# A change to a kernel

A Trainium2 kernel in raw Bass. Each change is traced through the code before it is run; then its result is given, and at the end why.

## The inputs

From the reference program:

~~~python
D_MODEL = 1024
BATCH = 1
SEQ = 512
DEPTH = 1
GRID_W = 64
CTX_LEN = 256
EPS = 1e-6
NA_HEADS = 8
HEAD_DIM = 64
NA_WIDTH = NA_HEADS * HEAD_DIM
NA_ROWS = 8
NA_COLS = 16
ROPE_THETA = 10000.0
SSD_HEADS = 8
SSD_HEAD_DIM = 64
SSD_WIDTH = SSD_HEADS * SSD_HEAD_DIM
SSD_GROUPS = 2
SSD_STATE = 128
SSD_CONV = 3
SSD_CHUNK = 128
GN = SSD_GROUPS * SSD_STATE
XBC_WIDTH = SSD_WIDTH + 2 * GN
MIX_WIDTH = NA_WIDTH + SSD_WIDTH
IN_WIDTH = 3 * NA_WIDTH + SSD_WIDTH + XBC_WIDTH + 2 * SSD_HEADS
D_FF = 2816
FFN_CONV = 3
N_MIXERS = 2
ATT_Q_HEADS = 16
ATT_KV_HEADS = 4
ATT_GROUP = ATT_Q_HEADS // ATT_KV_HEADS
ATT_HEAD_DIM = 64
WINDOW = 128
ATT_BLOCK = 128
REL_BUCKETS = 32
REL_MAX_DIST = 128
RET_HEADS = 4
RET_QK_DIM = D_MODEL // RET_HEADS
RET_V_DIM = 2 * RET_QK_DIM
RET_CHUNK = 128
ROPE_BASE = 10000.0
FFN_HIDDEN = -(-8 * D_MODEL // (3 * 256)) * 256
_drawn_inputs = setup_inputs
def setup_inputs(seed=0):
    out = dict(first_inputs(seed))
    for name, value in second_inputs(seed + 1).items():
        if name != "x":
            out[name + "_2"] = value
    return out
def setup_inputs(seed=0):
    import zlib
    import numpy as np
    out = dict(_drawn_inputs(seed))
    spreads = {}
    factors = {'ctx': 17.372,
     'rpb': 7.085,
     'ssd_conv_b': 8.0,
     'ssd_d': 8.0,
     'ffn_conv_b': 8.0,
     'att_sink_2': 8.0,
     'mix_norm_pre_2': 4.493,
     'mix_norm_post_2': 3.291,
     'ffn_norm_pre_2': 3.019,
     'ffn_norm_post_2': 4.415,
     'c_ctx': 5.075}
    for name, (base, spread) in spreads.items():
        noise = np.random.default_rng([zlib.crc32(name.encode()), seed]).standard_normal(out[name].shape)
        drawn = base * np.exp(spread * noise) if base else spread * noise
        out[name] = __import__('jax').numpy.asarray(drawn.astype(out[name].dtype))
    for name, factor in factors.items():
        out[name] = (out[name] * factor).astype(out[name].dtype)
    return out
~~~

## The kernel

This version passes the check below. Parts that the changes do not touch are left out, as marked.

~~~python
from contextlib import ExitStack
import concourse.bass as bass
import numpy as np
from concourse import mybir
ALU = mybir.AluOpType
ACT = mybir.ActivationFunctionType
F32 = mybir.dt.float32
F32R = mybir.dt.float32r
AX_X = mybir.AxisListType.X
P = 128
D = 1024
DC = D // P
S = 512
CTX = 256
ROWS = 8
# ... lines 16 to 18 left out
HEADS = 8
# ... lines 20 to 33 left out
VARIANT = [0, 1, 1, 2]
VAR_AT = [16, 8, 0]
# ... lines 36 to 44 left out
for _n, _w in [("ident", 128), ("trif", 128), ("trib", 128), ("ones", 128), ("mean", 128), ("mean512", 128), ("eps", 1), ("epseps", 1), ("sumtwo", 16)]:
# ... lines 46 to 50 left out
A_KT, A_KCT, A_X, A_XST, A_BT, A_CT, A_COS, A_SIN, A_TMP = 10752, 12800, 13824, 17920, 19968, 20992, 22016, 22528, 23040
# ... lines 52 to 54 left out
A_HIN, A_XW, A_STATE, A_XDT, A_CS, A_CB, A_E = 2048, [23040, 24576], 1024, 0, 10240, 14336, 22016
# ... lines 56 to 72 left out
def build(nc, T):
    es = ExitStack()
    with es:
# ... lines 76 to 79 left out
        ps = [es.enter_context(nc.psum_tensor(f"bank{i}", [P, 512], F32)) for i in range(8)]
# ... lines 81 to 107 left out
        def A(at, *dims):
            return view(arena, at, *dims)
# ... lines 110 to 113 left out
        ident, trif, trib, ones = con_("ident"), con_("trif"), con_("trib"), con_("ones")
# ... lines 115 to 126 left out
        dtok = view(small, 520, 6, 32)
        cscol = view(small, 712, 2, 48)
        tmp48 = view(small, 808, 2, 48)
        wend = view(small, 904, 2, 48)
# ... lines 131 to 154 left out
        low_chunks_read = sem("low_chunks_read")
        g_hi, g_split = sem("g_hi"), sem("g_split")
        out_done = sem("out_done")
        xrt_ps, xrt_out, prow_ps, prow_out = sem("xrt_ps"), sem("xrt_out"), sem("prow_ps"), sem("prow_out")
        o_done, o_sq, o_bias, o_root, o_inv, o_scaled = map(sem, ("o_done", "o_sq", "o_bias", "o_root", "o_inv", "o_scaled"))
        add_left, add_right, x_left, x_right, x_bias, x_root, x_inv, xn_left, xn_right = map(sem, (
            "add_left", "add_right", "x_left", "x_right", "x_bias", "x_root", "x_inv", "xn_left", "xn_right"))
        at1 = {n: sem(f"att1_{n}") for n in ("zero", "scores", "top", "nmax", "probs", "rinv", "norm", "ptr", "pt", "pv", "ohi", "olo")}
# ... lines 163 to 169 stand in the diff
        row_slot = [ada[:, 0:BLK], ada[:, BLK:], A(A_ACC1, BLK), A(A_ACC1 + BLK, BLK)]
        X, XR, HC = A(A_X, DC, S), A(A_XR, DC, S), A(A_HCTX, DC, CTX)
        row1, row2 = A(A_ROW1, 1024), A(A_ROW2, 1024)
        HID = A(A_HID, FC, S)
        q1, kT, kcT, vcT = view4(arena, A_QT, 4, 2, S), A(A_KT, 4, S), A(A_KCT, 4, CTX), A(A_VCT, 4, CTX)
        xsT, xscT, bT, bcT, cT, zT = (A(A_XST, 4, S), A(A_XSCT, 4, CTX), A(A_BT, 2, S), A(A_BCT, 2, CTX),
                                      A(A_CT, 2, S), A(A_ZT, 4, S))
        vkey, vctx, xtok, btok = A(A_VKEY, 8, 512), A(A_VCTX, 2, 512), A(A_XTOK, 6, 512), A(A_BTOK, 6, 256)
        cosT, sinT, tmp = A(A_COS, S), A(A_SIN, S), A(A_TMP, 4, 512)
# ... lines 179 to 188 left out
        def low_aside(pool, b):
            pool.wait_ge(hi_done, b + 1)
            for q in range(4):
                part = slice(q * 512, q * 512 + 512)
                last = nc.gpsimd.tensor_tensor(aside[b][1][:, part], w_raw[b % 2][:, part], aside[b][0][:, part], ALU.subtract)
# ... lines 194 to 208 left out
        def low(pool, b, off=0, used=None):
# ... lines 210 to 212 left out
            for q in range(4):
                part = slice(q * 512, q * 512 + 512)
                last = nc.gpsimd.tensor_tensor(w_lo[b % 2][:, part], w_raw[b % 2][:, part], w_hi[b % 2][:, part], ALU.subtract)
            last.then_inc(lo_done, 1)
        def chunk_products(b, ft, bank, k, first=0, final=DC - 1):
            hi, lo = (w[b % 2][:, :].rearrange("p (f k n) -> p f k n", f=2, k=DC) for w in (w_hi, w_lo))
            for m, (w, x) in enumerate(((hi, h_hi), (hi, h_lo), (lo, h_hi))):
# ... lines 220 to 242 left out
        def down_products(pe, b, off, gslot, bank_free=None):
            pe.wait_ge(lo_done, b + 1 + off)
            hi, lo = (w[b % 2][:, :].rearrange("p (k f n) -> p k f n", k=2, f=DC) for w in (w_hi, w_lo))
            def product(k, f):
                for m, (w, x) in enumerate(((hi, h_hi), (hi, h_lo), (lo, h_hi))):
# ... lines 248 to 264 left out
        def row_product(w, slot, k, t, h, start, stop):
            part, cols = slice(t * P, t * P + P), slice(512 * h, 512 * h + 512)
            for m, (x, n) in enumerate(((h_hi, 0), (h_lo, 0), (h_hi, 1))):
                last = nc.tensor.matmul(ps[2 * t + h][:, :], x[:, slot + k, part], w[n][:, k, cols], start=start and m == 0, stop=stop and m == 2)
# ... lines 269 to 287 left out
        def squares(act, r, c, src, buf, n=S, scale=1.0):
# ... lines 289 to 291 left out
            nc.scalar.activation(buf[:, k % 2, 0:n], src, ACT.Square, scale=scale).then_inc(sq_done, 1)
# ... lines 293 to 304 left out
        def mean(pe, r, buf, bank, n=S):
            pe.wait_ge(sq_used, 8 * r + 8)
            s = buf[:, 2, 0:n] if r != 1 else tmp[:, 3, 0:n]
            for t in range(n // P):
                last = nc.tensor.matmul(ps[bank][:, t:t + 1], s[:, t * P:(t + 1) * P], con_("mean")[:, 0:1], start=True, stop=True)
            last.then_inc(mean_done, 1)
        def mean_head(pe, r, buf, bank):
            pe.wait_ge(sq_used, 8 * r + 7)
            for t in range(4):
                nc.tensor.matmul(ps[bank][:, t:t + 1], buf[:, 2, t * P:(t + 1) * P], con_("mean")[:, 0:1], start=t == 0, stop=False)
        def mean_last(pe, r, buf, bank):
            pe.wait_ge(sq_done, 8 * r + 8)
            for t in range(4):
                last = nc.tensor.matmul(ps[bank][:, t:t + 1], buf[:, 1, t * P:(t + 1) * P], con_("mean")[:, 0:1], start=False, stop=t == 3)
# ... lines 319 to 323 left out
        def root(act, r, bank, n=S, eps="eps"):
# ... lines 325 to 329 left out
        def spread(pe, r, bank, n=S, of=None):
            if of is None:
                pe.wait_ge(scale_done, r + 1)
            col = rcol[r] if of is None else of
            for t in range(n // P):
                last = nc.tensor.matmul(ps[bank][:, t * P:(t + 1) * P], col[:, t:t + 1].to_broadcast([P, P]), ident, start=True, stop=True)
            return last
        def affine(act, m, gain, shift, xn, hb, aside=None, turned=None):
            for c in range(DC):
# ... lines 339 to 341 left out
                if c == 0 and m in (1, 2):
                    nc.scalar.activation(h_hi[:, c, :], src, ACT.Identity, bias=shift(c), scale=gain(c)).then_inc(aff_done, 1)
                    continue
                nc.scalar.activation(h_hi[:, c, :], src, ACT.Identity, bias=shift(c), scale=gain(c))
                if k >= 2:
                    act.wait_ge(h_low, k - 1)
                nc.scalar.activation(hb[:, c % 2, :], src, ACT.Identity, bias=shift(c),
                                     scale=gain(c)).then_inc(aff_done, 1)
                if c == 2 and aside:
                    aside()
        def normalise(dve, link, m, src, xn, hb, bank, gain, shift, aside=None):
            for c in range(DC + 1):
# ... lines 354 to 361 left out
                if c >= 1:
                    dve.wait_ge(aff_done, 8 * m + c)
                    nc.vector.tensor_tensor(h_lo[:, c - 1, :], hb[:, (c - 1) % 2, :], h_hi[:, c - 1, :],
                                            ALU.subtract).then_inc(h_low, 1)
# ... lines 366 to 398 left out
        NG = 16
        SCORE1, TURN1 = (4, 5, 6), (0, 1, 2, 3)
        prob1, pt1 = [A(at, 512) for at in A_PROB], [A(at, 4, 256) for at in A_PT]
        def attention1_pe(pe, turns):
# ... lines 403 to 410 left out
            def turn(G, odd):
# ... lines 412 to 417 left out
                for kb in range(4):
                    part = slice(kb * 128, (kb + 1) * 128)
                    last = nc.tensor.transpose(ps[TURN1[u % 4]][:, part], prob1[u % 4][:, part], ident)
                last.then_inc(s["ptr"], 1)
            def weigh(G):
                j, t = G // 4, G % 4
                pe.wait_ge(s["pt"], 2 * G + 2)
                if G:
                    pe.wait_ge(s["olo"], 2 * G)
                for kb in range(4):
                    for odd in range(2):
                        head, half = slice(128 * j + 64 * odd, 128 * j + 64 * odd + 64), slice(128 * odd, 128 * odd + 128)
# ... lines 430 to 442 left out
        def out1(G, odd):
            j, t = G // 4, G % 4
            rows, at = slice(64 * odd, 64 * odd + 64), 128 * odd
            hi, lo = (h[rows, j:j + 1, :].rearrange("p a (r t c) -> p (a t) r c", r=ROWS, t=4)[:, t] for h in (h_hi, h_lo))
            return hi, lo, ps[7][rows, at:at + 128].rearrange("p (r c) -> p r c", r=ROWS)
        def attention1_act(act, turns):
# ... lines 449 to 465 left out
            def out_high(G):
                act.wait_ge(s["pv"], G + 1)
                for odd in range(2):
                    hi, lo, src = out1(G, odd)
                    nc.scalar.activation(hi, src, ACT.Copy).then_inc(s["ohi"], 1)
# ... lines 471 to 480 left out
        def attention1_dve(dve, turns):
            s = at1
            def top(G, odd):
                j, t, u = G // 4, G % 4, 2 * G + odd
                local = ps[SCORE1[u % 3]][:, 0:256].rearrange("p (r c) -> p r c", r=ROWS)
                at, col = VAR_AT[VARIANT[t]], slice(u % 16, u % 16 + 1)
                dve.wait_ge(s["scores"], u + 1)
                nc.vector.tensor_tensor(local, local, mask[:, VARIANT[t]], ALU.add).then_inc(s["top"], 1)
                nc.vector.tensor_reduce(ctx_top[:, col], ps[SCORE1[u % 3]][:, 256:512], AX_X, ALU.min).then_inc(s["top"], 1)
                dve.wait_ge(s["top"], 2 * u + 2)
                nc.vector.tensor_tensor_reduce(out=local, in0=local, in1=bias_w[:, :, 2 * j + odd, at:at + 32], scale=-1.0,
                                               scalar=ctx_top[:, col], op0=ALU.add, op1=ALU.min,
                                               accum_out=neg_max[:, col]).then_inc(s["nmax"], 1)
# ... lines 494 to 497 left out
            def out_low(G):
                for odd in range(2):
                    dve.wait_ge(s["ohi"], 2 * G + odd + 1)
                    hi, lo, src = out1(G, odd)
                    nc.vector.tensor_tensor(lo, src, hi, ALU.subtract).then_inc(s["olo"], 1)
            for G in turns:
# ... lines 504 to 510 left out
                if G in (5, 7, 9, 11):
# ... lines 512 to 514 left out
                    part = slice(q * 512, q * 512 + 512)
# ... lines 516 to 524 left out
        NG = 16
# ... lines 526 to 530 left out
        def span2(G):
            g, t = G // 4, G % 4
            lo, hi = max(t - 1, 0), min(t + 1, 3) + 1
# ... lines 534 to 539 left out
        def attention2_pe(pe, ahead):
            s = at2
            def scores(G, hq):
                g, t, lo, hi = span2(G)
# ... lines 544 to 550 left out
            def turn(G, hq):
                g, t, lo, hi = span2(G)
# ... lines 553 to 557 left out
                for kb in range(hi - lo):
                    part = slice(kb * 128, (kb + 1) * 128)
                    last = nc.tensor.transpose(ps[hq][:, part], prob2[:, (4 * G + hq) % 8, part], ident)
                last.then_inc(s["ptr"], 1)
            def weigh(G):
                g, t, lo, hi = span2(G)
                pe.wait_ge(s["pt_act"], 3 * G + 3)
                pe.wait_ge(s["pt_dve"], G + 1)
                if G:
                    pe.wait_ge(s["olo"], G)
                for odd in range(2):
                    for kb in range(hi - lo):
                        last = nc.tensor.matmul(ps[7][64 * odd:64 * odd + 64, 0:256], vtok2[:, lo + kb, g, :],
                                                pt2[:, G % 2, kb, 256 * odd:256 * odd + 256], start=kb == 0, stop=kb == hi - lo - 1)
# ... lines 572 to 581 left out
            for G in range(1, NG + 2):
                if G == 4:
                    pe.wait_ge(tile_free, F_UP2)
                if 2 <= G < NG:
                    scores(G, 0)
                    scores(G, 1)
                if G == NG + 1:
                    pe.wait_ge(s["probs"], 4 * NG)
                    pe.wait_ge(lo_done, B_O + 1)
                    for half in O_AHEAD:
                        row_product(row_weights(B_O), 0, 0, *half, True, False)
                if G >= 2:
                    weigh(G - 2)
                if G < NG:
                    scores(G, 2)
                if 1 <= G <= NG:
                    for hq in range(4):
                        turn(G - 1, hq)
                if G < NG:
# ... lines 601 to 604 left out
        def attention2_act(act, ahead):
            s = at2
            def exp(G, hq):
                g, t, lo, hi = span2(G)
# ... lines 609 to 612 left out
                w = 128 * (hi - lo)
                nc.scalar.activation(prob2[:, u % 8, 0:w], ps[SCORE2[u % 3]][:, 0:w], ACT.Exp, scale=-1.0, bias=neg_max[:, u % 16:u % 16 + 1],
                                     accum_out=row_sum[:, u % 16:u % 16 + 1]).then_inc(s["probs"], 1)
            def copy(G, hq):
                g, t, lo, hi = span2(G)
# ... lines 618 to 621 left out
                n = hi - lo
# ... lines 623 to 627 left out
            def sink_exp(G, pair):
                two = pair_of(G, pair)
                act.wait_ge(s["sinkin"], 2 * G + pair + 1)
                nc.scalar.activation(sink_e[:, two], sink_in[:, two], ACT.Exp).then_inc(s["sinke"], 1)
# ... lines 632 to 642 left out
            for G in range(1, NG + 2):
                if G == 6:
                    high(act, B_O + 1)
                if 2 <= G < NG:
                    exp(G, 0)
                    exp(G, 1)
                if G < NG:
# ... lines 650 to 652 left out
                if 1 <= G <= NG:
                    copy(G - 1, 0)
                if G < NG:
                    exp(G, 2)
                if 1 <= G <= NG:
                    copy(G - 1, 1)
                    copy(G - 1, 2)
                if G < NG:
                    exp(G, 3)
                    sink_exp(G, 1)
        def attention2_dve(dve, link, ahead):
# ... lines 664 to 666 left out
            def top(G, hq):
                g, t, lo, hi = span2(G)
                u, w, off = 4 * G + hq, 128 * (hi - lo), (1 - (t - lo)) * 128
# ... lines 670 to 673 left out
                nc.vector.tensor_tensor_reduce(out=ps[SCORE2[u % 3]][:, 0:w], in0=ps[SCORE2[u % 3]][:, 0:w], in1=b2[:, g % 2, hq, off:off + w], scale=-1.0,
# ... lines 675 to 685 left out
            def out_low(G):
                dve.wait_ge(s["ohi"], G + 1)
                nc.vector.tensor_tensor(out2(G, h_lo), ps[7][:, 0:256].rearrange("p (a n) -> p a n", a=2), out2(G, h_hi), ALU.subtract)\
                    .then_inc(s["olo"], 1)
            def copy(G):
                g, t, lo, hi = span2(G)
                u, n = 4 * G + 3, hi - lo
# ... lines 693 to 712 left out
            for G in range(1, NG + 2):
                if 2 <= G < NG:
                    top(G, 0)
                if 2 <= G <= NG:
                    inverse(G - 1, 1)
                if 2 <= G < NG:
                    top(G, 1)
                    sink_input(G, 0)
                if G < NG:
# ... lines 722 to 724 left out
                if G < NG:
                    inverse(G, 0)
                if 1 <= G <= NG:
                    copy(G - 1)
                if G < NG:
                    top(G, 3)
                    sink_input(G, 1)
        def attention2_pool(pool):
            s = at2
            for G in range(NG):
                g, t, lo, hi = span2(G)
                for hq in range(4):
                    if hq % 2 == 0:
                        pool.wait_ge(s["rinv"], 2 * G + hq // 2 + 1)
                    u, w = 4 * G + hq, 128 * (hi - lo)
                    nc.gpsimd.tensor_scalar(prob2[:, u % 8, 0:w], prob2[:, u % 8, 0:w], row_inv[:, u % 16:u % 16 + 1], 1.0,
                                            ALU.mult, ALU.mult).then_inc(s["norm"], 1)
                if G in (8, 9, 10, 11):
                    if G == 8:
                        pool.wait_ge(hi_done, B_O + 2)
                    part = slice((G - 8) * 512, (G - 8) * 512 + 512)
                    last = nc.gpsimd.tensor_tensor(w_lo[0][:, part], w_raw[0][:, part], w_hi[0][:, part], ALU.subtract)
                    if G == 11:
                        last.then_inc(lo_done, 1)
        hin = A(A_HIN, 8, 512)
# ... lines 750 to 758 stand in the diff
        AFTER = [[None, 0, 1, 2, 3], [None, 3, 2, 1, 0]]
        tri = [trif, trib]
        def heads(v):
            return v.rearrange("p (h q) -> p h q", h=8)
        def groups(v):
            return v.rearrange("p (g e) i -> p g e i", g=2)
        def chunk_of(v, c):
            return v[:, :, c * 128:(c + 1) * 128]
        def ssd_pool():
            pool = nc.gpsimd
            pool.wait_ge(sd["wend"], 3)
            for n in range(10):
                d, c = n % 2, ORDER[n % 2][n // 2]
                if n >= 2:
                    pool.wait_ge(sd["st"], n - 1)
                w = wend[:, d, c * 8:(c + 1) * 8].unsqueeze(2).to_broadcast([P, 8, 64])
# ... lines 775 to 787 stand in the diff
                    y_gate(pool, c - 1)
            y_gate(pool, 3)
        def y_gate(pool, c):
            pool.wait_ge(sd["yf"], c + 1)
            nc.gpsimd.tensor_tensor(chunk_of(xsT, c), chunk_of(xsT, c), chunk_of(zT, c), ALU.mult).then_inc(sd["yz"], 1)
        def ssd_pe(pe):
            for n in range(10):
                d, k = n % 2, n // 2
# ... lines 796 to 799 left out
                    last = nc.tensor.matmul(ps[5 + d][:, g * 256:(g + 1) * 256], btok[:, ORDER[d][k], g * 128:(g + 1) * 128],
                                            xw[d][:, g * 256:(g + 1) * 256], start=True, stop=True)
                last.then_inc(sd["st"], 1)
            def sums(c):
                if c:
                    pe.wait_ge(sd["cb"], 2 * c)
                for g in range(2):
                    last = nc.tensor.matmul(ps[0][:, g * 128:(g + 1) * 128], chunk_of(bT, c)[:, g], chunk_of(cT, c)[:, g],
# ... lines 808 to 832 stand in the diff
                    pe.wait_ge(sd["cbf"], 2 * c + d + 1)
                    for h in range(HEADS):
                        out, cols = head_out(h)
                        last = nc.tensor.matmul(out, x_dt[u][:, cols], decay[u][:, h, :], start=False, stop=d == 1 and h >= 6)
                last.then_inc(sd["y"], 1)
            def y_mean(c):
                pe.wait_ge(sd["sq"], c + 1)
# ... lines 840 to 859 stand in the diff
            outputs(3)
            y_mean(2)
            lead_half(2)
            y_mean(3)
            lead_half(3)
        def y_spread(pe):
            pe.wait_ge(sd["root"], 2)
            for t in range(4):
# ... lines 868 to 888 stand in the diff
            y_squares(act, 2)
            y_squares(act, 3)
            act.wait_ge(sd["mean"], 4)
            nc.scalar.activation(y_root, ps[7][:, 0:4], ACT.Sqrt, bias=con_("eps")).then_inc(sd["root"], 1)
            for hp in range(4):
                act.wait_ge(sd["yn"], hp + 1)
                nc.scalar.activation(h_hi[:, 4 + hp, :], xsT[:, hp, :], ACT.Copy).then_inc(sd["hi"], 1)
        def y_squares(act, c):
            act.wait_ge(sd["yz"], c + 1)
            if c:
                act.wait_ge(sd["mean"], c)
            nc.scalar.activation(y_sq, chunk_of(xsT, c), ACT.Square).then_inc(sd["sq"], 1)
        def ssd_dve(dve, link):
            for n in range(10):
                d, k, c = n % 2, n // 2, ORDER[n % 2][n // 2]
                new = state0[:, d, :] if k == 0 else hin[:, 4 * d + AFTER[d][k], :]
                if k:
                    old = state0[:, d, :] if k == 1 else hin[:, 4 * d + AFTER[d][k - 1], :]
                    dec = cdec[:, c * 16 + 8 * d:c * 16 + 8 * d + 8].unsqueeze(2).to_broadcast([P, 8, 64])
                    dve.wait_ge(sd["stf"], n - 1)
                    link(nc.vector.tensor_tensor(heads(new), heads(old), dec, ALU.mult))
# ... lines 910 to 915 left out
            def exponents(n):
                c, d = n // 2, n % 2
                if d == 0:
                    dve.wait_ge(sd["cb"], 2 * c + 1)
                    if c >= 2:
                        dve.wait_ge(sd["cbf"], n - 2)
                    for e in range(2):
                        last = nc.vector.tensor_tensor(cbm[c % 2][:, 2 * e:2 * e + 2, :],
# ... lines 924 to 937 stand in the diff
                cb = cbm[c % 2][:, 2 * d:2 * d + 2, :].unsqueeze(2).to_broadcast([P, 2, 4, 128])
                nc.vector.tensor_tensor(groups(decay[n % 4]), groups(decay[n % 4]), cb, ALU.mult).then_inc(sd["cbf"], 1)
            def y_out(c):
                dve.wait_ge(sd["y"], c + 1)
                for f in range(4):
                    dst = xsT[:, f, c * 128:(c + 1) * 128]
                    last = nc.vector.scalar_tensor_tensor(out=dst, in0=dst, scalar=par_("d")[:, f:f + 1],
# ... lines 945 to 959 stand in the diff
            nc.vector.reciprocal(y_root, y_root).then_inc(sd["root"], 1)
            dve.wait_ge(sd["root"], 3)
            for hp in range(5):
                if hp < 4:
                    nc.vector.scalar_tensor_tensor(out=xsT[:, hp, :], in0=xsT[:, hp, :], scalar=par_("ssdnorm")[:, hp:hp + 1],
                                                   in1=ps[7][:, :], op0=ALU.mult, op1=ALU.mult).then_inc(sd["yn"], 1)
                if hp:
                    dve.wait_ge(sd["hi"], hp)
                    nc.vector.tensor_tensor(h_lo[:, 3 + hp, :], xsT[:, hp - 1, :], h_hi[:, 3 + hp, :], ALU.subtract)\
                        .then_inc(sd["lo"], 1)
# ... lines 970 to 1048 left out
        def _(pool):
# ... lines 1050 to 1058 left out
            nc.gpsimd.memset(A(A_QT, 4096), 0.0).then_inc(at1["zero"], 1)
# ... lines 1060 to 1101 left out
        def _(pe):
            pe.wait_ge(silu_done, 1)
            for k in range(8):
# ... lines 1105 to 1108 left out
                if k == 5:
                    pe.wait_ge(con_in, 16)
                    mean(pe, 0, SQ1, 4)
                if k == 6:
                    spread(pe, 0, 4).then_inc(scale_out, 1)
            mean(pe, 1, SQ1, 5, CTX)
            pe.wait_ge(row_out, 1)
            rows = A(A_ACC1, 2048)
            for f in range(16):
                last = nc.tensor.transpose(ps[6][:, 2 * f:2 * f + 2], rows[0:2, f * 128:(f + 1) * 128], ident[0:2, 0:2])
            last.then_inc(modt_done, 1)
            spread(pe, 1, 5, CTX).then_inc(scale_out, 1)
            for k in range(DC):
                last = nc.tensor.matmul(ps[2 + k // 4][:, k % 4 * P:(k % 4 + 1) * P], silu_c[:, k, 0:1].to_broadcast([P, P]), ident,
                                        start=True, stop=True)
            last.then_inc(row1_done, 1)
            def ctx_product(n, off=0):
                hi, lo = (w[(n // 2) % 2][:, :].rearrange("p (f k n) -> p f k n", f=2, k=DC) for w in (w_hi, w_lo))
                if n >= 2:
                    pe.wait_ge(ctx_free, n - 1 + off)
                for k in range(DC):
                    if n == 0 and k % 2 == 0:
                        pe.wait_ge(hctx_low, k // 2 + 1)
                    for m, (w, x) in enumerate(((hi, hc_hi), (hi, hc_lo), (lo, hc_hi))):
# ... lines 1133 to 1193 left out
            def dt_sums():
# ... lines 1195 to 1197 left out
                nc.tensor.matmul(ps[5][:, 96:192], ones, dtok[:, :, 16:32], start=True, stop=True).then_inc(sd["cs"], 1)
# ... lines 1199 to 1210 left out
            pe.wait_ge(sd["wend"], 2)
# ... lines 1212 to 1267 left out
            for k in range(4, DC):
                pe.wait_ge(sd["lo"], k - 3)
# ... lines 1270 to 1293 left out
                last = nc.tensor.matmul(ps[4][:, 4 + t:5 + t], SQF[:, 2, t * P:(t + 1) * P], con_("mean")[:, 0:1], start=True, stop=True)
# ... lines 1295 to 1327 left out
            for t in range(4):
                for f in range(2):
                    at = (t % 2) * 256 + f * 128
                    last = nc.tensor.transpose(ps[4 + t // 2][:, at:at + 128], vt2[:, f, t * 128:(t + 1) * 128], ident)
# ... lines 1332 to 1340 left out
            def output_products():
                for j in range(2):
                    pe.wait_ge(lo_done, B_O + j + 1)
                    w = row_weights(B_O + j)
                    for k in range(2):
                        for t in range(4):
                            for h in range(2):
                                if j == 0 and k == 0:
                                    if (t, h) in O_AHEAD:
                                        continue
                                    if (t, h) == (3, 1):
                                        pe.wait_ge(at2["olo"], NG)
# ... lines 1353 to 1356 left out
            def turn_normed(f, ts):
                for t in ts:
                    last = nc.tensor.transpose(ps[4 + f % 4][:, t * P:(t + 1) * P], XN[:, t, f * P:(f + 1) * P], ident)
# ... lines 1360 to 1423 left out
        def _(act):
# ... lines 1425 to 1434 left out
            root(act, 0, 4)
# ... lines 1436 to 1441 left out
            for j in range(4):
                last = nc.scalar.activation(A(A_ACC1, 2048)[0:2, j * 512:(j + 1) * 512], ps[j][0:2, :], ACT.Copy)
            last.then_inc(row_out, 1)
            root(act, 1, 5, CTX)
# ... lines 1446 to 1450 left out
            for c in range(DC):
                nc.scalar.activation(hc_hi[:, c, :], HC[:, c, :], ACT.Identity, bias=mod1[:, c, 1:2], scale=gain1[:, c, 1:2]).then_inc(hctx_high, 1)
                act.wait_ge(hctx_high, 2 * c + 1)
                nc.scalar.activation(HC[:, c, :], HC[:, c, :], ACT.Identity, bias=mod1[:, c, 1:2],
                                     scale=gain1[:, c, 1:2]).then_inc(hctx_high, 1)
            taps = 0
            for n, (kind, j) in enumerate(KINDS):
# ... lines 1458 to 1464 left out
                if kind in ("xs", "b", "c"):
                    m = {"xs": 0, "b": 4, "c": 6}[kind] + j
                    todo = [({"xs": xsT, "b": bT, "c": cT}[kind], ps[n % 4][:, :], tmp[:, 2, :], half_used, tile_free)]
                    if n < N_CTX:
                        todo.append(({"xs": xscT, "b": bcT}[kind], ps[4 + n % 2][:, 0:CTX], tmp[:, 3, 0:CTX], ctx_done, ctx_free))
                    for dst, src, buf, made, summed in todo:
# ... lines 1471 to 1474 left out
                        nc.scalar.activation(buf, src, ACT.Identity, bias=conv[:, 3, m:m + 1],
                                             scale=conv[:, 1, m:m + 1]).then_inc(tap_done, 1)
# ... lines 1477 to 1489 left out
                if kind == "z" and j == 1:
                    nc.scalar.activation(neg_a, par_("alog"), ACT.Exp).then_inc(dt_act, 1)
                    act.wait_ge(dt_dve, 1)
                    nc.scalar.activation(dt_col[1], dt_col[1], ACT.Exp).then_inc(dt_act, 1)
# ... lines 1494 to 1511 left out
                    if k == 16:
                        act.wait_ge(ada_used, 24)
                    nc.scalar.activation(TR[k][1], ps[6 + k % 2][:, :], ACT.Copy).then_inc(tr_out, 1)
                if n % 2 and n < 23:
                    high(act, n // 2 + 2)
                if 5 <= n < 8:
                    load_ada(act, T["ada1"][2 * n + 2], 2 * n + 2)
# ... lines 1519 to 1524 stand in the diff
            attention1_act(act, range(2, 4))
            high(act, B_OUT + 1)
            attention1_act(act, range(4, NG + 2))
            ssd_act(act)
            def gate(b0, f0, conv_taps, u, i=0):
                act.wait_ge(tile_free, f0 + 2 * u - 2 + 4 * i)
                act.wait_ge(half_used, 2 * b0 + 2 * u + 1 + 4 * i)
                buf, bank = HB2[:, u % 2, :], ps[2 * (u % 2)]
                if conv_taps:
                    j = 2 * i + u
                    nc.scalar.activation(buf, bank[:, :], ACT.Identity, bias=fconv[:, 3, bass.ds(j, 1)],
                                         scale=fconv[:, 1, bass.ds(j, 1)]).then_inc(tap_done, 1)
# ... lines 1537 to 1591 left out
            root(act, 2, 4)
# ... lines 1593 to 1596 left out
            def both_squares(f):
                act.wait_ge(down_free, f + 1)
                squares(act, 3, f, XR[:, f, :], SQ2, scale=final_eps[:, f:f + 1])
# ... lines 1600 to 1606 left out
            root(act, 3, 4, eps="epseps")
# ... lines 1608 to 1613 left out
            def qk_highs(n):
# ... lines 1615 to 1619 left out
                else:
                    for k in range(2):
                        last = nc.scalar.activation(q2[0:64, 2 * (n - 4) + k, :], ps[n % 4][64 * k:64 * k + 64, :], ACT.Copy, scale=0.125)
# ... lines 1623 to 1653 left out
            act.wait_ge(at2["olo"], NG)
# ... lines 1655 to 1658 left out
            def y_statistic(q, t):
                squared = junk if q < 4 else junk_end
                for h in range(2):
                    act.wait_ge(o_done, 2 * q + h + 1)
                    col = 2 * t + h
                    nc.scalar.activation(squared[:, h, :], ps[col][:, :], ACT.Square, accum_out=y_part[:, col:col + 1]).then_inc(o_sq, 1)
                act.wait_ge(o_sq, 2 * q + 2)
                act.wait_ge(o_bias, q + 1)
                nc.scalar.activation(y_inverse[:, t:t + 1], y_part[:, 2 * t + 1:2 * t + 2], ACT.Sqrt, bias=y_mean[:, t:t + 1],
                                     scale=1.0 / D).then_inc(o_root, 1)
            def x_statistic(t):
# ... lines 1670 to 1673 left out
                nc.scalar.activation(x_inverse[:, t:t + 1], x_part[:, 2 * t:2 * t + 1], ACT.Sqrt, bias=x_mean[:, t:t + 1],
                                     scale=1.0 / D).then_inc(x_root, 1)
                act.wait_ge(x_inv, t + 1)
                nc.scalar.activation(XN[:, t, 512:D], XRT[:, t, 512:D], ACT.Copy, scale=x_inverse[:, t:t + 1]).then_inc(xn_right, 1)
# ... lines 1678 to 1702 left out
        def _(dve):
            link = Chain(dve, dve_ch)
            def add_ada1(c):
                s = c % 2
                dve.wait_ge(ada_in[s], 16 * (c // 2 - 3))
                for f in range(2):
                    at, src = 2 * (c - 8) + f, ada[:, s * BLK + f * D:s * BLK + (f + 1) * D]
                    last = nc.vector.tensor_tensor_reduce(out=src, in0=src, in1=row1, scale=1.0, scalar=par_("adab")[:, 16 + at:17 + at],
# ... lines 1711 to 1743 left out
            for c in range(DC):
                dve.wait_ge(aff_done, c + 1)
                nc.vector.tensor_tensor(h_lo[:, c, :], HB1[:, c % 2, :], h_hi[:, c, :], ALU.subtract).then_inc(h_low, 1)
                if c == 1:
                    dve.wait_ge(scale_out, 2)
                    nc.vector.tensor_tensor(HC, HC, ps[5][:, 0:CTX].unsqueeze(1).to_broadcast([P, DC, CTX]), ALU.mult).then_inc(hctx_scaled, 1)
# ... lines 1750 to 1753 left out
            for c in range(0, DC, 2):
                dve.wait_ge(hctx_high, 2 * c + 4)
                nc.vector.tensor_tensor(hc_lo[:, c:c + 2, :], HC[:, c:c + 2, :], hc_hi[:, c:c + 2, :], ALU.subtract).then_inc(hctx_low, 1)
            dve.wait_ge(wdt_h, 1)
            nc.vector.tensor_tensor(wdt_parts[:, :, 16:32], wdt[:].rearrange("p (k n) -> p k n", k=DC), wdt_parts[:, :, 0:16], ALU.subtract).then_inc(wdt_ready, 1)
# ... lines 1759 to 1779 left out
            def dt_step(j):
                r = dt_col
                if j == 0:
# ... lines 1783 to 1790 left out
                    nc.vector.tensor_tensor(r[1], r[1], r[3], ALU.subtract).then_inc(dt_dve, 1)
# ... lines 1792 to 1801 left out
                elif j == 2:
# ... lines 1803 to 1808 left out
                    last.then_inc(sd["col"], 1)
            taps = 0
            for n, (kind, j) in enumerate(KINDS):
# ... lines 1812 to 1827 left out
                elif kind == "q":
                    if j == 0:
                        dve.wait_ge(at1["zero"], 1)
# ... lines 1831 to 1854 left out
                if n == 20:
                    dve.wait_ge(sd["wend"], 2)
# ... lines 1857 to 1859 left out
                    last.then_inc(sd["wend"], 1)
# ... lines 1861 to 1863 left out
            dve.wait_ge(sd["wend"], 3)
# ... lines 1865 to 1874 left out
            nc.vector.tensor_tensor(w_lo[0][:], w_raw[0][:], w_hi[0][:], ALU.subtract).then_inc(lo_done, 1)
# ... lines 1876 to 1969 left out
            def add_row(q, t, post):
# ... lines 1971 to 1978 left out
                for h in range(2):
                    half = slice(512 * h, 512 * h + 512)
                    nc.vector.scalar_tensor_tensor(out=turn_sum[:, t % 2, half], in0=ps[2 * t + h][:, :], scalar=y_inverse[:, t:t + 1],
                                                   in1=post[:, half], op0=ALU.mult, op1=ALU.mult).then_inc(o_scaled, 1)
# ... lines 1983 to 2004 left out
            for c in range(DC):
                dve.wait_ge(aff_done, 24 + c + 1)
                nc.vector.tensor_tensor(h_lo[:, c, :], HB2[:, c % 2, :], h_hi[:, c, :], ALU.subtract).then_inc(h_low, 1)
# ... lines 2008 to 2061 left out
def kernel(**inputs):
# ... lines 2063 to 2065 left out
    def cols(v):
# ... lines 2067 to 2127 left out
~~~

## The check

Each version is built for the chip and then run in the instruction-level simulator with its race detector on. The run must end, and the outputs must be finite and agree with the reference within bounds. A version can fail by a data race, a semaphore race, a deadlock, NaN or inf, wrong values, a read of memory that it has not written, or a refusal by the build. The simulator fills memory that was never written with NaN and refuses most reads of bytes that still belong to an earlier tile.

## Change 1, to the kernel above

~~~diff
--- before.py
+++ after.py
@@ -163,7 +163,7 @@
         at2 = {n: sem(f"att2_{n}") for n in ("scores", "nmax", "probs", "sinkin", "sinke", "rinv", "norm",
                                               "ptr", "pt_act", "pt_dve", "pv", "ohi", "olo")}
         sd = {n: sem(f"ssd_{n}") for n in ("tr", "tok", "cs", "col", "wend", "xw", "st", "stf", "cb", "cbf", "bc",
-                                           "diff", "dmin", "dexp", "e", "bcf", "m", "y", "yf", "yz", "sq", "mean", "root", "yn", "hi", "lo")}
+                                           "diff", "dmin", "dexp", "z", "t", "m", "y", "yf", "yz", "sq", "mean", "root", "yn", "hi", "lo")}
         brow_dram = nc.dram_tensor("bias_rows", (16, 512), F32, kind="Internal").ap()
         copies_dram = nc.dram_tensor("bias_copies", (16, P, 512), F32, kind="Internal").ap()
         block = es.enter_context(nc.Block())
@@ -750,9 +750,9 @@
         state0, xw = A(A_STATE, 2, 512), [A(at, 512) for at in A_XW]
         decay = [view(ada, 1024 * u, 8, 128) for u in range(4)]
         x_dt = [A(A_XDT + 512 * u, 512) for u in range(4)]
-        c_exp = [A(A_CS + 1024 * u, 8, 128) for u in range(4)]
+        carry = [A(A_CS + 512 * n, 512) for n in range(8)]
+        ecum = tmp48
         cbm = [A(A_CB + 512 * u, 4, 128) for u in range(2)]
-        ex = [A(A_E + 1024 * u, 8, 128) for u in range(2)]
         y_root = small[:, 1004:1008]
         y_sq = ysq_buf[:, :].rearrange("p (f n) -> p f n", f=4)
         ORDER = [[4, 5, 0, 1, 2], [5, 4, 3, 2, 1]]
@@ -775,13 +775,10 @@
                 nc.gpsimd.tensor_tensor(heads(xw[d]), heads(xtok[:, c, :]), w, ALU.mult).then_inc(sd["xw"], 1)
             for n in range(8):
                 c, d = n // 2, n % 2
-                pool.wait_ge(sd["e"], n + 1)
                 if n == 0:
                     pool.wait_ge(at1["pv"], NG)
                 if n >= 4:
                     pool.wait_ge(sd["y"], c - 1)
-                cfac = chunk_of(cT, c).unsqueeze(2).to_broadcast([P, 2, 4, 128])
-                nc.gpsimd.tensor_tensor(groups(c_exp[n % 4]), groups(ex[d]), cfac, ALU.mult).then_inc(sd["bcf"], 1)
                 dtc = dtok[:, c, 8 * d:8 * d + 8].unsqueeze(2).to_broadcast([P, 8, 64])
                 nc.gpsimd.tensor_tensor(heads(x_dt[n % 4]), heads(xtok[:, c, :]), dtc, ALU.mult).then_inc(sd["m"], 1)
                 if n >= 3 and d == 1:
@@ -808,25 +805,33 @@
                                             start=True, stop=True)
                 last.then_inc(sd["cb"], 1)
                 for d in range(2):
-                    n = 2 * c + d
-                    if n >= 2:
-                        pe.wait_ge(sd["diff"], n - 1)
-                    for h in range(HEADS):
-                        col = dtok[:, c, 16 + 8 * d + h:17 + 8 * d + h]
-                        last = nc.tensor.matmul(ps[1 + 2 * d + h // 4][:, (h % 4) * 128:(h % 4 + 1) * 128],
-                                                col.to_broadcast([P, P]), tri[d], start=True, stop=True)
-                    last.then_inc(sd["bc"], 1)
+                    for half in range(2):
+                        m = 4 * c + 2 * d + half
+                        if m >= 3:
+                            pe.wait_ge(sd["diff"], m - 2)
+                        for h in range(4):
+                            col = dtok[:, c, 16 + 8 * d + 4 * half + h:17 + 8 * d + 4 * half + h]
+                            last = nc.tensor.matmul(ps[1 + m % 3][:, h * 128:(h + 1) * 128],
+                                                    col.to_broadcast([P, P]), tri[d], start=True, stop=True)
+                        last.then_inc(sd["bc"], 1)
+            def carried(c):
+                for d in range(2):
+                    if c:
+                        pe.wait_ge(sd["t"], 2 * c + d - 1)
+                    for g in range(2):
+                        last = nc.tensor.matmul(ps[4 + 3 * d][:, g * 256:(g + 1) * 256], chunk_of(cT, c)[:, g], hin[:, 4 * d + c, g * 256:(g + 1) * 256],
+                                                start=True, stop=True)
+                    last.then_inc(sd["z"], 1)
             def outputs(c):
                 if c >= 2:
                     pe.wait_ge(sd["yf"], c - 1)
                 def head_out(h):
                     return ps[5 + c % 2][64 * (h % 2):64 * (h % 2) + 64, h // 2 * 128:(h // 2 + 1) * 128], slice(h * 64, h * 64 + 64)
                 for d in range(2):
-                    u = 2 * (c % 2) + d
-                    pe.wait_ge(sd["bcf"], 2 * c + d + 1)
-                    for h in range(HEADS):
-                        out, cols = head_out(h)
-                        nc.tensor.matmul(out, hin[:, 4 * d + c, cols], c_exp[u][:, h, :], start=d == 0 and h < 2, stop=False)
+                    pe.wait_ge(sd["t"], 2 * c + d + 1)
+                    for f in range(4):
+                        part = slice(f * 128, (f + 1) * 128)
+                        nc.tensor.matmul(ps[5 + c % 2][:, part], carry[2 * c + d][:, part], ident, start=d == 0 and f == 0, stop=False)
                 for d in range(2):
                     u = 2 * (c % 2) + d
                     pe.wait_ge(sd["m"], 2 * c + d + 1)
@@ -840,20 +845,22 @@
                 for f in range(4):
                     last = nc.tensor.matmul(ps[7][:, c:c + 1], y_sq[:, f, :], con_("mean512")[:, 0:1], start=f == 0, stop=f == 3)
                 last.then_inc(sd["mean"], 1)
+            pe.wait_ge(at1["olo"], 2 * NG)
             sums(0)
             pe.wait_ge(sd["stf"], 10)
+            carried(0)
             def lead_half(k):
                 for n in range(4):
                     chunk_products(B_OUT + n // 2, n % 2, ps[n], k)
             for c in range(3):
+                carried(c + 1)
                 sums(c + 1)
                 outputs(c)
-            pe.wait_ge(at1["olo"], 2 * NG)
+            pe.wait_ge(sd["t"], 8)
             y_mean(0)
             pe.wait_ge(lo_done, B_OUT + 2)
             pe.wait_ge(sd["cb"], 8)
-            pe.wait_ge(sd["e"], 8)
-            pe.wait_ge(sd["diff"], 8)
+            pe.wait_ge(sd["diff"], 16)
             lead_half(0)
             y_mean(1)
             lead_half(1)
@@ -868,21 +875,11 @@
                 last = nc.tensor.matmul(ps[7][:, t * P:(t + 1) * P], y_root[:, t:t + 1].to_broadcast([P, P]), ident, start=True, stop=True)
             last.then_inc(sd["root"], 1)
         def ssd_act(act):
-            for n in range(9):
-                if n < 8:
-                    c, d = n // 2, n % 2
-                    act.wait_ge(sd["bc"], n + 1)
-                    if n >= 2:
-                        act.wait_ge(sd["bcf"], n - 1)
-                    for half in range(2):
-                        last = nc.scalar.activation(ex[d][:, 4 * half:4 * half + 4, :].rearrange("p a b -> p (a b)"),
-                                                    ps[1 + 2 * d + half][:, :], ACT.Exp)
-                    last.then_inc(sd["e"], 1)
-                if n:
-                    act.wait_ge(sd["diff"], n)
-                    nc.scalar.activation(decay[(n - 1) % 4], decay[(n - 1) % 4], ACT.Relu, scale=-1.0).then_inc(sd["dmin"], 1)
-                    act.wait_ge(sd["dmin"], n)
-                    nc.scalar.activation(decay[(n - 1) % 4], decay[(n - 1) % 4], ACT.Exp, scale=-1.0).then_inc(sd["dexp"], 1)
+            for n in range(1, 9):
+                act.wait_ge(sd["diff"], 2 * n)
+                nc.scalar.activation(decay[(n - 1) % 4], decay[(n - 1) % 4], ACT.Relu, scale=-1.0).then_inc(sd["dmin"], 1)
+                act.wait_ge(sd["dmin"], n)
+                nc.scalar.activation(decay[(n - 1) % 4], decay[(n - 1) % 4], ACT.Exp, scale=-1.0).then_inc(sd["dexp"], 1)
                 if n >= 6 and n % 2 == 0:
                     y_squares(act, n // 2 - 3)
             sqrt_table()
@@ -924,14 +921,19 @@
                                                        ps[0][:, 0:256].rearrange("p (g i) -> p g i", g=2),
                                                        tri[e].unsqueeze(1).to_broadcast([P, 2, 128]), ALU.mult)
                     last.then_inc(sd["cb"], 1)
-                dve.wait_ge(sd["e"], n + 1)
                 if n >= 4:
                     dve.wait_ge(sd["y"], c - 1)
                 for half in range(2):
+                    dve.wait_ge(sd["bc"], 2 * n + half + 1)
                     col = cscol[:, d, c * 8 + 4 * half:c * 8 + 4 * half + 4].unsqueeze(2).to_broadcast([P, 4, 128])
-                    last = nc.vector.tensor_tensor(decay[n % 4][:, 4 * half:4 * half + 4, :],
-                                                   ps[1 + 2 * d + half][:, :].rearrange("p (h i) -> p h i", h=4), col, ALU.subtract)
-                last.then_inc(sd["diff"], 1)
+                    nc.vector.tensor_tensor(decay[n % 4][:, 4 * half:4 * half + 4, :],
+                                            ps[1 + (2 * n + half) % 3][:, :].rearrange("p (h i) -> p h i", h=4), col, ALU.subtract)\
+                        .then_inc(sd["diff"], 1)
+            def carry_out(n):
+                c, d = n // 2, n % 2
+                dve.wait_ge(sd["z"], n + 1)
+                nc.vector.tensor_tensor(heads(carry[n]), heads(ps[4 + 3 * d][:, :]),
+                                        ecum[:, d, c * 8:c * 8 + 8].unsqueeze(2).to_broadcast([P, 8, 64]), ALU.mult).then_inc(sd["t"], 1)
             def factors(n):
                 c, d = n // 2, n % 2
                 dve.wait_ge(sd["dexp"], n + 1)
@@ -945,15 +947,21 @@
                                                           in1=ps[5 + c % 2][:, f * 128:(f + 1) * 128], op0=ALU.mult, op1=ALU.add)
                 last.then_inc(sd["yf"], 1)
             exponents(0)
+            carry_out(0)
+            carry_out(1)
             for n in range(8):
                 if n % 2:
                     factors(n)
                     if n < 7:
                         exponents(n + 1)
+                    if n < 6:
+                        carry_out(n + 2)
                     if n >= 3:
                         y_out(n // 2 - 1)
                 else:
                     exponents(n + 1)
+                    if n < 6:
+                        carry_out(n + 2)
                     factors(n)
             y_out(3)
             dve.wait_ge(sd["root"], 1)
@@ -1519,6 +1527,8 @@
                 if kind == "q" and j == 1:
                     act.wait_ge(sd["col"], 1)
                     nc.scalar.activation(wend, tmp48, ACT.Exp).then_inc(sd["wend"], 1)
+                    act.wait_ge(sd["wend"], 1)
+                    nc.scalar.activation(ecum, cscol, ACT.Exp)
                     nc.scalar.activation(cdec[:, :], ps[5][:, 96:192], ACT.Exp).then_inc(sd["wend"], 1)
                 if kind == "q" and j == 2:
                     attention1_act(act, range(1))
~~~

### Trace

**Step 1. The diff, hunk by hunk.**
- Semaphores: `e`, `bcf` removed; `z`, `t` added.
- Buffers: `c_exp` becomes `carry`, eight [128,512] at A_CS; `ex` goes; `ecum` is a new name for `tmp48`.
- Pool: loses the `e` wait and the `c_exp` product; keeps `x_dt`.
- PE `sums`: half-bank units `m` in banks 1..3. New `carried(c)` in banks 4 and 7. `outputs` adds `carry` through `ident`. The `olo` wait moves up; `t` 8 and `diff` 16 are awaited at the end.
- ACT: no `ex`; waits `diff` 2n.
- DVE: waits `bc` per half, counts `diff` per half, new `carry_out`.
- ACT projection loop: exp of `cscol` into `ecum`.

**Step 2. Is the algebra kept?** Before, each head added hin.T @ (C * exp(bc)). Now `carried` gives [token, head*64] = C.T @ hin, with both groups filling columns 0..255 and 256..511. `carry_out` scales by `ecum[:, d, c*8:c*8+8]`, per token and head. `bc` at column i is the masked running sum that `cscol` holds per token: `decay` subtracts one from the other. Multiplying by `ident` with `carry[:, part]` stationary yields part.T: 128 rows are heads 2f and 2f+1, columns f*128. That is the layout of `head_out`. Values agree.

**Step 3. Written bits in banks 5 and 6.** `start=d == 0 and f == 0` now writes 128 partitions, so per the Trainium skill's PSUM page it clears the whole bank over four quadrants. f = 1..3 find clear bits and overwrite; d = 1 and the `x_dt` products add. One start replaces the old two half-height starts correctly.

**Step 4. `ecum` over `tmp48`.** DVE writes `tmp48` before `col` 1. ACT reads it for `wend` (inc 1), waits `wend` 1, then writes `ecum` from `cscol`, which `col` also covers. The write has no increment; the next ACT instruction, `cdec`, raises `wend` to 2. The skill gives ScalarE a strict FIFO queue, but FIFO issue alone is not completion, so does `wend` cover `ecum`? The same queue signals only the last of the four copies into A_ACC1 before `row_out`, which PE then reads in full, and that version passes. So an increment on the later ACT instruction covers earlier ones under this check. DVE waits `wend` 3 before `ssd_dve`. Whether lines 1857 to 1859 touch `tmp48` is left out.

**Step 5. Carry bytes.** 8*512 = 4096 elements, 10240..14336, exactly the old `c_exp` range, ending where `cbm` starts. First DVE write follows `z` 1, which PE raises after `olo` 32, thus after every attention read of kT and kcT. No slot is reused, since n runs 0..7, so no WAR exists.

**Step 6. Pool without `e`.** `x_dt[2]` and `x_dt[3]` sit at 1024..2048, which is `state0`. The old `e` wait at n = 2 required `bc` 3, issued after PE's `stf` 10. Can Pool now overwrite `state0` while DVE needs it? Pool's tenth `xw` waits `st` 8, meaning PE's state product n = 7 is complete. That product starts bank 6 afresh, the bank that DVE read for n = 5, so it must follow DVE's read for n = 5; the wait itself lies in lines 796 to 799, left out, and the passing kernel could not reuse the bank race-free without it. `state0` is written at n = 0, 1 and read only at n = 2, 3 (`k == 1`). DVE at n = 4, 5 also waits `stf` 3, 4, so those reads are complete first. `state0` is dead before Pool gets there. `x_dt[0..1]` still wait `pv` NG. From n = 4, `y` c-1 protects reuse.

**Step 7. The bc ring.** m = 2n + half, bank 1 + m%3 on both PE and DVE. Unit m reuses the bank of m-3, whose read raises `diff` to m-2: the exact wait. m = 3 waits 1, m = 7 waits 5, m = 15 waits 13. ACT waits `diff` 2n, so both halves of `decay[n-1]` are there. Losing `e` in `exponents` loses no ACT ordering on `ada`: before `exponents(n)` reuses a `decay` slot, `factors(n - 4)` has waited `dexp` n-3 from ACT.

**Step 8. Banks 4 and 7.** Attention used 4 for scores and 7 for outputs. `olo` 32 precedes `carried(0)` and follows all their reads. `carried(c)` direction d waits `t` 2c+d-1, the count that `carry_out(2(c-1)+d)` reaches: c = 1 waits 1, 2; c = 3 waits 5, 6. `y_mean(0)` writes bank 7 after `t` 8.

**Step 9. Deadlock trace.** PE: sums(0) needs `diff` 1 at m = 3; DVE gives it from `bc` 1 in exponents(0). The state updates before it need only PE work already issued. carried(0) gives `z` 2; DVE does carry_out 0, 1, then exponents(1), and wants `z` 3 for carry_out(2). PE carried(1) needs `t` 1, 2: done. sums(1) m = 7 needs `diff` 5; DVE reaches exponents(2) after factors 0, 1, which need only ACT. carry_out(4) wants `z` 5, after outputs(0): that needs `t` 2, `m` 2, `cbf` 2, all earlier. carried(2) needs `t` 4: carry_out(3) precedes. sums(2) m = 11 needs `diff` 9, from exponents(4), which wants `y` 1: raised before sums(2). carry_out(6) wants `z` 7, after outputs(1), with `t` 4, `cbf` 4 met. carried(3) needs `t` 6: carry_out(5) precedes. sums(3) m = 15 needs `diff` 13 from exponents(6), with `y` 2 met. outputs(2) needs `t` 6, `yf` 1: met. `t` reaches 8 at n = 5 and `diff` 16 at n = 6, before DVE's final y_out(3). y_mean(0) needs `sq` 1, through y_gate(0) from `yf` 1: met. The chain ends.

**Step 10. Semaphores and operands.** `t` and `diff` rise only on DVE, `z` and `bc` only on PE. `carry_out` and `exponents` have one PSUM input each. Pool touches no PSUM. No printed line still uses `e` or `bcf`; unprinted uses cannot be seen.

**Step 11. Weighing.** The riskiest new access is Pool's `x_dt[2]` over `state0`, closed by `pool.wait_ge(sd["st"], n - 1)` through bank 6's reuse. Next is `ecum`, closed by the `cdec` increment. No fault was found; the forecast is a pass, with the left-out lines as the remaining doubt.

Verdict before the run: it passes the check (chance of passing: 83 in 100).

### Result

The version passed the check. It also gave the right result on a Trainium2 chip.

## Why change 1 passed

A near version deadlocked:

~~~text
DeadlockException: Deadlock detected!
simulate(): machine quiescent with 72 timeline(s) still parked — deadlock:
  core 0 I-121: parked on SemWait { wait: SyncWait { sync_type: semaphore, id: 222, ant_name: Some("ssd_y"), wait_mode: sem_ge_imm, wait_value: Some(4), wait_reg: None }, receive_overhead_ns: 0 }
  core 0 I-2513: parked on SemWait { wait: SyncWait { sync_type: semaphore, id: 216, ant_name: Some("ssd_diff"), wait_mode: sem_ge_imm, wait_value: Some(3), wait_reg: None }, receive_overhead_ns: 29 }
[cut]
~~~

From that version to this one:

~~~diff
--- before.py
+++ after.py
@@ -854,6 +854,6 @@
                     chunk_products(B_OUT + n // 2, n % 2, ps[n], k)
             for c in range(3):
+                carried(c + 1)
                 sums(c + 1)
-                carried(c + 1)
                 outputs(c)
             pe.wait_ge(sd["t"], 8)
@@ -951,14 +951,16 @@
             carry_out(1)
             for n in range(8):
-                if n < 6:
-                    carry_out(n + 2)
                 if n % 2:
                     factors(n)
                     if n < 7:
                         exponents(n + 1)
+                    if n < 6:
+                        carry_out(n + 2)
                     if n >= 3:
                         y_out(n // 2 - 1)
                 else:
                     exponents(n + 1)
+                    if n < 6:
+                        carry_out(n + 2)
                     factors(n)
             y_out(3)
~~~

The likeliest place to break is the ring between `sums`, `exponents`, `carried` and `carry_out`. In this version PE runs `carried(c + 1)` before `sums(c + 1)`. Its waits ask only for `t` counts that DVE reaches from PE work issued before it. In turn, `carry_out(n + 2)` stands behind `exponents(n + 1)`, so `z` 3 and `diff` 3 both come without a cycle.

The near version had both the other way round. After `carry_out(1)`, DVE went straight to `carry_out(2)`, which waits `z` 3. `diff` then stood at 2, from `exponents(0)`. PE ran `sums(1)` before `carried(1)`, and at m = 5 it waits `diff` m - 2 = 3, which only `exponents(1)` raises, behind `carry_out(2)`. The message shows `ssd_diff` parked at 3. In the printed code only m = 5 waits for that value, since ACT waits even counts. DVE's park on `z` is in the cut part, so likely. The waiter on `ssd_y` 4 is not identified; it likely follows from the stall.

By the code, the PE order decides. With only the DVE lines moved, m = 7 would need `diff` 5 from `exponents(2)`, behind `carry_out(2)`, a cycle again. With only the PE lines moved, the printed counts close. Neither was run.

The trace in hindsight. The forecast was right. Step 9 decided it: it ran the PE and DVE orders against each other. Its counts recompute: m = 3, 7, 11 and 15 need `diff` 1, 5, 9 and 13; `carried(2)` needs up to `t` 4 and `carried(3)` up to `t` 6; `t` reaches 8 at n = 5 and `diff` 16 at n = 6. One wording in step 1 is false: the units m are not half-bank, since each writes four heads of 128 columns and so fills a whole 512-column bank; the counts do not depend on it. Step 11 ranked the `x_dt[2]` write and `ecum` as riskiest, whereas the near run shows that the order in step 9 was. Step 6 rested on lines left out, the bank 6 wait, and step 4 on left-out lines near `tmp48` and on the `row_out` precedent. The pass settles both doubts for the checker; the one chip result was also right.

To carry over. When a change adds a produce-and-scale pair between two in-order engines that already trade a ring of PSUM banks, list both engines' wait orders side by side. Check that each wait's increment is not queued behind a wait that needs the first engine to move on.
